# A change to a kernel

A Trainium2 kernel in raw Bass. Each change is traced through the code before it is run; then its result is given, and at the end why.

## The inputs

From the reference program:

~~~python
D_MODEL = 1024
BATCH = 1
SEQ = 2048
DEPTH = 1
CONV_WIDTH = 1024
CONV_KERNEL = 31
N_HEADS = 8
QK_NOPE_DIM = 128
QK_ROPE_DIM = 64
V_DIM = 128
Q_LORA_RANK = 256
KV_LORA_RANK = 256
ATTN_WIDTH = N_HEADS * V_DIM
ROPE_THETA = 10000.0
Q_BLOCK = 128
EPS = 1e-6
IN_SIZES = (
    CONV_WIDTH,
    CONV_WIDTH,
    CONV_WIDTH,
    Q_LORA_RANK,
    KV_LORA_RANK,
    QK_ROPE_DIM,
    ATTN_WIDTH,
    D_MODEL,
    D_MODEL,
)
IN_COLS = 3 * CONV_WIDTH + Q_LORA_RANK + KV_LORA_RANK + QK_ROPE_DIM + ATTN_WIDTH + 2 * D_MODEL
kernel_name = 'hybrid_conformer_mla_block'
_drawn_inputs = setup_inputs
def setup_inputs(seed: int = 0) -> dict:
    key = jax.random.key(seed)
    ks = jax.random.split(key, 24)
    f32 = jnp.float32
    def nrm(k, shape, fan_in, mult=1.0):
        return jax.random.normal(k, shape, f32) * (mult * fan_in ** -0.5)
    def gain(k, shape):
        return 1.0 + 0.02 * jax.random.normal(k, shape, f32)
    x = jax.random.normal(ks[0], (BATCH, SEQ, D_MODEL), f32)
    c = jax.random.normal(ks[1], (BATCH, D_MODEL), f32)
    offsets = jax.random.randint(ks[2], (BATCH, 1), 0, 2048, jnp.int32)
    positions = (offsets + jnp.arange(SEQ, dtype=jnp.int32)[None, :]).astype(jnp.int32)
    return {
        'x': x,
        'c': c,
        'positions': positions,
        'w_ada': nrm(ks[3], (DEPTH, D_MODEL, 3 * D_MODEL), D_MODEL, 0.5),
        'b_ada': 0.02 * jax.random.normal(ks[4], (DEPTH, 3 * D_MODEL), f32),
        'norm_w': gain(ks[5], (DEPTH, D_MODEL)),
        'w_in': nrm(ks[6], (DEPTH, D_MODEL, IN_COLS), D_MODEL),
        'conv_w': nrm(ks[7], (DEPTH, CONV_KERNEL, CONV_WIDTH), CONV_KERNEL),
        'conv_b': 0.02 * jax.random.normal(ks[8], (DEPTH, CONV_WIDTH), f32),
        'conv_ln_w': gain(ks[9], (DEPTH, CONV_WIDTH)),
        'conv_ln_b': 0.02 * jax.random.normal(ks[10], (DEPTH, CONV_WIDTH), f32),
        'w_conv_out': nrm(ks[11], (DEPTH, CONV_WIDTH, D_MODEL), CONV_WIDTH),
        'q_norm_w': gain(ks[12], (DEPTH, Q_LORA_RANK)),
        'w_uq': nrm(ks[13], (DEPTH, Q_LORA_RANK, N_HEADS * (QK_NOPE_DIM + QK_ROPE_DIM)), Q_LORA_RANK),
        'kv_norm_w': gain(ks[14], (DEPTH, KV_LORA_RANK)),
        'w_ukv': nrm(ks[15], (DEPTH, KV_LORA_RANK, N_HEADS * (QK_NOPE_DIM + V_DIM)), KV_LORA_RANK),
        'w_attn_out': nrm(ks[16], (DEPTH, ATTN_WIDTH, D_MODEL), ATTN_WIDTH),
        'w_out': nrm(ks[17], (DEPTH, D_MODEL, D_MODEL), D_MODEL),
        'final_norm_w': gain(ks[18], (D_MODEL,)),
    }
def setup_inputs(seed=0):
    import zlib
    import numpy as np
    out = dict(_drawn_inputs(seed))
    spreads = {}
    factors = {'b_ada': 8.0,
     'norm_w': 8.0,
     'conv_b': 28.959,
     'conv_ln_w': 39.264,
     'conv_ln_b': 39.882,
     'q_norm_w': 8.0,
     'w_uq': 5.661,
     'kv_norm_w': 8.0,
     'final_norm_w': 8.573}
    for name, (base, spread) in spreads.items():
        noise = np.random.default_rng([zlib.crc32(name.encode()), seed]).standard_normal(out[name].shape)
        drawn = base * np.exp(spread * noise) if base else spread * noise
        out[name] = __import__('jax').numpy.asarray(drawn.astype(out[name].dtype))
    for name, factor in factors.items():
        out[name] = (out[name] * factor).astype(out[name].dtype)
    return out
~~~

## The kernel

This version passes the check below. Parts that the changes do not touch are left out, as marked.

~~~python
from contextlib import ExitStack
import concourse.bass as bass
from concourse import mybir
ALU = mybir.AluOpType
ACT = mybir.ActivationFunctionType
AX = mybir.AxisListType
F32 = mybir.dt.float32
F32R = mybir.dt.float32r
BF16 = mybir.dt.bfloat16
I32 = mybir.dt.int32
P = 128
D = 1024
KT = D // P
S = 2048
TC = 512
NC_ = S // TC
TAPS = 31
H = 8
NOPE, ROPE, VD = 128, 64, 128
LAT = 256
LT = LAT // P
# ... lines 22 to 30 left out
KVH = NOPE + VD
# ... lines 32 to 34 left out
def split3(pe, out, wh, wl, xh, xl, first, last):
    pe.matmul(out, wh, xh, start=first, stop=False)
    pe.matmul(out, wh, xl, start=False, stop=False)
    return pe.matmul(out, wl, xh, start=False, stop=last)
class Kernel:
    def __init__(self, nc, ctx, ins, out):
# ... lines 41 to 45 left out
        self.q_norm_w, self.kv_norm_w, self.w_uq, self.w_ukv = (
            ins["q_norm_w"], ins["kv_norm_w"], ins["w_uq"], ins["w_ukv"])
# ... lines 48 to 51 left out
        self.ckv_dram = dram("ckv_dram", [2, P, LT, S], F32)
        self.kr_dram = dram("kr_dram", [2, ROPE, S], F32)
        self.trig_dram = dram("trig_dram", [P, S], F32)
        self.agate_dram = dram("agate_dram", [D, S], F32)
        self.bgate_dram = dram("bgate_dram", [D, S], F32)
# ... lines 57 to 59 left out
        self.z_dram = dram("z_dram", [D, S], F32)
        self.qlat_dram = dram("qlat_dram", [NC_, P, 2, LT, TC], F32)
        self.v_dram = dram("v_dram", [H * P, S // P, VD], F32)
# ... lines 63 to 65 left out
        sb = lambda n, s, d: ctx.enter_context(nc.sbuf_tensor(n, s, d))
# ... lines 67 to 74 left out
def front_phase(k):
    nc = k.nc
    PRE = 5
# ... lines 78 to 81 left out
    FUNC = {"glu": ACT.Sigmoid, "val": ACT.Copy, "ga": ACT.Sigmoid, "gb": ACT.Sigmoid,
            "agate": ACT.Silu, "bgate": ACT.Silu}
    PRE_COLS = [C_CQ, C_CQ + P, C_CKV, C_CKV + P, None]
    PAD = TAPS - 1
# ... lines 86 to 92 left out
    GCOLS = 128
    N_GATE = D // GCOLS
# ... lines 95 to 100 stand in the diff
    Z_AT = 8
    QB = TC // P
    TT = S // P
    ADA_J = 2 * D // TC
    KH = KT // 2
# ... lines 106 to 112 left out
    with ExitStack() as ctx:
        sb = lambda n, s, d: ctx.enter_context(nc.sbuf_tensor(n, s, d))
        sems = []
        def sem(name):
            sems.append(nc.alloc_semaphore(name))
            return sems[-1]
        raw = k.raw
        wada0 = sb("wada_gate", [P, KT, GCOLS], F32)
        w_hi = [sb(f"w_hi{i}", [P, KT, P], F32R) for i in range(2)]
        w_lo = [sb(f"w_lo{i}", [P, KT, P], F32R) for i in range(2)]
        u = sb("u", [P, PAD + S], F32)
        acc = sb("acc", [P, S], F32)
        sg = sb("sg", [P, S], F32)
        lat = sb("lat", [P, LT, S], F32)
        stage = lat[:, LT - 1, :].rearrange("p (c n) -> p c n", c=NC_)
        part = sb("part", [P, 2, LT, TC], F32)
# ... lines 129 to 135 left out
        ps = ctx.enter_context(nc.psum_tensor("ps_proj", [P, 2 * NC_, TC], F32))
# ... lines 137 to 146 left out
        z_conv, z_gate = z_buf[:Z_SLOTS], z_buf[Z_SLOTS:]
        chunk = lambda c: slice(c * TC, (c + 1) * TC)
        z_rows = lambda h: slice(h % H * P, (h % H + 1) * P)
        z_cols = lambda h: slice(h // H * ZW, (h // H + 1) * ZW)
        taps = lat[0:TAPS, 0, 0:D]
# ... lines 152 to 162 stand in the diff
        c_in = sem("c_in")
        params_in = sem("params_in")
# ... lines 165 to 182 left out
        raw_in = [sem(f"raw_in{i}") for i in range(2)]
        hi_made = sem("w_hi_made")
        lo_made = sem("w_lo_made")
        chunk_mm = sem("chunk_mm")
        chunk_out = sem("chunk_out")
        stored = sem("stored")
# ... lines 189 to 197 left out
        z_out = [sem(f"z_out{i}") for i in range(Z_SLOTS)]
        z_centred, z_scaled, z_silu, z_done = sem("z_centred"), sem("z_scaled"), sem("z_silu"), sem("z_done")
# ... lines 200 to 203 left out
        trig_out = sem("trig_out")
# ... lines 205 to 211 left out
        part_hi_out, part_lo_out = sem("part_hi_out"), sem("part_lo_out")
        kpe_step, kpe_read = sem("kpe_step"), sem("kpe_read")
        kr_split, kr_out = sem("kr_split"), sem("kr_out")
# ... lines 215 to 217 left out
        gate_mm = sem("gate_mm")
        gate_read = sem("gate_read")
# ... lines 220 to 237 stand in the diff
        def last_store(kind):
# ... lines 239 to 244 stand in the diff
            return w_hi[tile % 2], w_lo[tile % 2]
        def bank(tile, c):
            return tile % 2 * NC_ + c
        with nc.Block() as block:
            @block.sync
            def _(sp):
# ... lines 251 to 258 left out
                def tile_weights(tile):
                    slot = tile % 2
                    if tile == KEY:
                        for to, at, n in ((0, 0, ROPE), (ROPE, ROPE // 2, ROPE // 2), (ROPE + ROPE // 2, 0, ROPE // 2)):
                            sp.dma_start(raw[slot][:, :, to:to + n],
                                         w_in[:, :, C_KPE + at:C_KPE + at + n]).then_inc(raw_in[slot], 16)
                        return
                    kind, i = kind_of(tile)
                    col = PRE_COLS[tile] if tile < PRE else COLS[kind] + i * P
                    sp.dma_start(raw[slot][:], w_in[:, :, col:col + P]).then_inc(raw_in[slot], 16)
# ... lines 269 to 312 left out
                sp.dma_start(k.kr_dram[0], kr_hi.bitcast(F32)).then_inc(kr_out, 16)
# ... lines 314 to 316 left out
                sp.dma_start(k.kr_dram[1], ang[0:ROPE, :]).then_inc(kr_out, 16)
                sp.wait_ge(lo_made, 7)
                tile_weights(8)
# ... lines 320 to 330 stand in the diff
                            sp.dma_start(k.z_dram[z_rows(h), z_cols(h)], z_conv[h % Z_SLOTS]).then_inc(z_out[h % Z_SLOTS], 16)
                    if kind in OUTS:
                        sp.wait_ge(chunk_out, outs_before(tile) + NC_)
                        sp.dma_start(OUTS[kind][i * P:(i + 1) * P, :], lat[:, LT - 1, :]).then_inc(stored, 16)
                    ready = i if kind == "val" and i else H if tile == TAIL + 1 else 0
# ... lines 336 to 349 stand in the diff
                    act.wait_ge(raw_in[tile % 2], raw_need(tile))
                    if tile == 2:
                        act.wait_ge(h_lo_done, N_PIECE)
                    elif tile > 2:
                        act.wait_ge(chunk_mm, max(2, tile - 1) * NC_)
                    act.activation(weights(tile)[0][:], raw[tile % 2][:], ACT.Copy).then_inc(hi_made, 1)
# ... lines 356 to 445 left out
                def ln_roots():
                    for c in range(NC_):
                        act.wait_ge(ln_var_mm, c + 1)
                        act.activation(spread[:, chunk(c)], ps[:, c, :], ACT.Sqrt, bias=k.eps[:]).then_inc(ln_root, 1)
                def silu(h):
                    i, s = h % H, h % Z_SLOTS
                    act.wait_ge(z_scaled, h + 1)
# ... lines 453 to 459 stand in the diff
                            act.wait_ge(chunk_mm, mm_no(tile, c))
                            dst = sg[:, chunk(c)] if kind == "glu" else stage[:, c, :]
# ... lines 462 to 468 left out
                            act.activation(dst, ps[:, bank(tile, c), :], FUNC[kind]).then_inc(chunk_out, 1)
                        if tile == PRE and c == 1:
                            act.wait_ge(kpe_step, 6)
                            act.wait_ge(part_hi_out, 16 * NC_)
                            act.wait_ge(part_lo_out, 16 * NC_)
                            act.activation(kr_hi, ang[0:ROPE, :], ACT.Copy).then_inc(kr_split, 1)
                            hi_of(NC_)
# ... lines 476 to 486 stand in the diff
                            hi_of(n)
# ... lines 488 to 493 stand in the diff
                pool.memset(k.mask[:], 0.0).then_inc(consts, 1)
                pool.memset(k.mean_mat[:], 1.0 / D).then_inc(consts, 1)
# ... lines 496 to 510 left out
                def split_lo(tile):
                    pool.wait_ge(hi_made, tile + 1)
                    pool.tensor_tensor(weights(tile)[1][:], raw[tile % 2][:], weights(tile)[0][:].bitcast(F32),
                                       ALU.subtract).then_inc(lo_made, 1)
# ... lines 515 to 551 left out
                def load_z(h):
                    s = h % Z_SLOTS
                    if h >= Z_SLOTS:
                        pool.wait_ge(z_out[s], 16 * (h // Z_SLOTS))
                    pool.dma_start(z_conv[s], k.conv_dram[z_rows(h), z_cols(h)]).then_inc(z_in[s], 16)
                    pool.dma_start(z_gate[s], k.agate_dram[z_rows(h), z_cols(h)]).then_inc(z_in[s], 16)
                for tile in range(PRE + 1, N_TILES):
                    if tile == TAIL + 2:
                        pool.wait_ge(conv_out, 16 * H)
                        pool.wait_ge(stored, last_store("agate"))
                        pool.wait_ge(stats_done, H)
                        pool.wait_ge(ln_sum, NC_)
                    if tile >= TAIL + 2:
# ... lines 565 to 571 stand in the diff
                def invert_x(g):
                    s = ss[:, g * QB:(g + 1) * QB]
# ... lines 574 to 603 left out
                dve.tensor_scalar_add(gain[:], gain[:], 1.0).then_inc(ada_vec, 1)
                dve.wait_ge(ada_vec, 3)
# ... lines 606 to 612 stand in the diff
                    dve.tensor_tensor(lo, full[n % 2], hi.bitcast(F32), ALU.subtract).then_inc(h_lo_done, 1)
                    if n % QB == QB - 1 and n < TT - QB:
# ... lines 615 to 768 left out
                for h in range(N_Z):
                    if h % H == H // 2 and h // H + 1 < NC_:
                        invert(h // H + 1)
# ... lines 772 to 777 stand in the diff
                    kind, i = kind_of(tile)
                    if kind == "val":
                        pe.wait_ge(val_used, i * NC_ + c + 1)
                    elif kind == "key":
                        pe.wait_ge(kpe_read, c + 1)
                    else:
                        pe.wait_ge(chunk_out, out_no(tile, c))
                def ada_products(j):
                    pe.wait_ge(ada_step, KT * (j + 1))
                    for m in range(TC // P):
                        for h in range(2):
                            mm = pe.matmul(ps_ada[:, j * QB + m:j * QB + m + 1], ada_acc[j % 2][:, h, m * P:(m + 1) * P],
                                           k.mean_mat[:, 0:1], start=(h == 0), stop=(h == 1))
                    mm.then_inc(ada_mm, 1)
                def turn_x(n):
# ... lines 793 to 804 left out
                    for j in range(QB):
                        at = x_at[g * QB + j][:, t // 4, t % 4 * P:(t % 4 + 1) * P]
                        mm = pe.transpose(ps[:, b, j * P:(j + 1) * P], at, k.ident[:])
# ... lines 808 to 818 left out
                for t in range(KT):
                    mm = pe.transpose(ps_par[:, P + t * TAPS:P + (t + 1) * TAPS], taps[:, t * P:(t + 1) * P],
                                      k.ident[0:TAPS, 0:TAPS])
                mm.then_inc(params_t, 1)
                ada_products(2)
                ada_products(3)
                pe.wait_ge(lo_made, 2)
                for n in range(N_PIECE):
                    g, t = divmod(n, KT)
# ... lines 828 to 835 stand in the diff
                    if n == KT - 1:
# ... lines 837 to 854 left out
                def ln_means():
                    pe.wait_ge(stats_done, H)
                    for c in range(NC_):
                        bank_free(TAIL, c)
                        pe.matmul(ps[:, NC_ + c, :], k.mean_mat[:], mean[:, chunk(c)], start=True, stop=True).then_inc(ln_mm, 1)
                def ln_variances():
                    for c in range(NC_):
                        bank_free(TAIL + 1, c)
# ... lines 863 to 870 stand in the diff
                            mean_of(n)
# ... lines 872 to 875 left out
                        bank_free(tile - 2, c)
                        if tile == TAIL + 2:
# ... lines 878 to 887 stand in the diff
                                pe.wait_ge(chunk_out, out_no(3, c))
                                pe.matmul(ps[:, NC_ + c, n % 2 * GCOLS:(n % 2 + 1) * GCOLS], k.mean_mat[:], gate_acc[n % 2],
                                          start=True, stop=True).then_inc(gate_mm, 1)
                        if tile == TAIL + 1 and c == 1:
# ... lines 892 to 1004 stand in the diff
    half = ROPE // 2
    return [(k.head_raw[:, :, 0:QH], w_uq[:, :, 0:QH]),
            (k.head_raw[:, :, QH:QH + half], w_uq[:, :, NOPE + half:QH]),
            (k.head_raw[:, :, QH + half:QH + ROPE], w_uq[:, :, NOPE:NOPE + half]),
            (k.head_raw[:, :, 2 * P:3 * P], w_ukv[:, :, 0:NOPE])]
def attention_phase(k):
    nc = k.nc
    QB = TC // P
    ORDER = [0, 3, 1, 2]
    SCALE = float(NOPE + ROPE) ** -0.5
    RING = 5
    BLOCKS = [(g, b) for g in ORDER for b in range(QB)]
    TILES = [(g, j) for g in ORDER for j in range(QB * (g + 1))]
    N_CHUNK = sum(g + 1 for g, _ in BLOCKS)
# ... lines 1019 to 1021 left out
    SLOTS = 3
# ... lines 1023 to 1092 left out
    with ExitStack() as ctx:
        sb = lambda n, s, d: ctx.enter_context(nc.sbuf_tensor(n, s, d))
# ... lines 1095 to 1108 stand in the diff
        nbias = sb("nbias", [P, 16], F32)
        rsum = sb("rsum", [P, 16, NC_], F32)
        rinv = sb("rinv", [P, 16], F32)
        ps = ctx.enter_context(nc.psum_tensor("ps_ring", [P, RING, TC], F32))
        ps_t = ctx.enter_context(nc.psum_tensor("ps_t", [P, 2, TC], F32))
        ps_o = ctx.enter_context(nc.psum_tensor("ps_o", [P, TC], F32))
        raw_in = sem("head_w_in")
# ... lines 1116 to 1120 left out
        w_hi_made, w_lo_made = sem("head_w_hi"), sem("head_w_lo")
# ... lines 1122 to 1167 left out
        w_ukv = k.w_ukv.rearrange("o (t p) n -> p (o t) n", p=P)
        N_RAW = 4
        HALF = ROPE // 2
        with nc.Block() as block:
# ... lines 1172 to 1247 left out
                def project(e, at, n, prol):
                    kind, c = e
                    use = N_CHUNK + n
                    bank = ps[:, use % RING, :]
                    if prol:
                        if n >= RING:
                            pe.wait_ge(proj_free, n - RING + 1)
                    else:
                        ring_wait(at, use)
                    cols = {"QN": 0, "QR": P, "K": 2 * P}[kind]
                    w = slice(cols, cols + P)
                    if kind in ("QN", "QR"):
                        if kind == "QN":
                            pe.wait_ge(qlat_in[c % 2], (c // 2 + 1) * 16 if prol else at.i * 32 + (32 + (c // 2 + 1) * 16))
                        for t in range(LT):
                            mm = split3(pe, bank, wh[:, t, w], wl[:, t, w], qlat[c % 2][:, 0, t, :],
                                        qlat[c % 2][:, 1, t, :], t == 0, t == LT - 1)
                    else:
                        s = slice(c * TC, (c + 1) * TC)
                        for t in range(LT):
                            mm = split3(pe, bank, wh[:, t, w], wl[:, t, w], k.ckv_hi[:, t, s], k.ckv_lo[:, t, s],
                                        t == 0, t == LT - 1)
                    mm.then_inc(proj_mm, 1)
# ... lines 1271 to 1394 left out
            def _(dve):
                dve.sem_inc(t_lo, LO_CREDIT)
                dve.sem_inc(o_done, O_CREDIT)
                def run(ev, at, prol=False):
                    number = order_of(ev)
                    for kind, n in ev:
# ... lines 1401 to 1450 left out
                        elif kind == "E":
                            g, b = BLOCKS[n]
                            dve.wait_ge(exp_done, at.scores(chunk_no[n, g] + 1))
                            if g:
# ... lines 1455 to 1457 left out
                                src = rinv[:, n:n + 1]
                            else:
                                src = rsum[:, n, 0:1]
# ... lines 1461 to 1475 left out
                with dve.Fori(0, H - 1) as i:
                    run(body, At(i))
# ... lines 1478 to 1483 stand in the diff
                pool.sem_inc(pv_done, PV_CREDIT)
                def run(ev, at, prol=False):
                    for kind, n in ev:
                        if kind == "W":
                            pool.wait_ge(w_hi_made, at.i + 2)
                            pool.tensor_tensor(wl[:], raw[:], wh[:].bitcast(F32), ALU.subtract).then_inc(w_lo_made, 1)
# ... lines 1490 to 1511 left out
def output_phase(k):
    nc = k.nc
    N = NC_
    BANKS = 6
    SL = 3
    U_CONV, U_END = N * KT, 2 * N * KT
    PER = TC // P
    TT = S // P
# ... lines 1520 to 1523 left out
    with ExitStack() as ctx:
        sb = lambda n, s, d: ctx.enter_context(nc.sbuf_tensor(n, s, d))
        sem = lambda n: ctx.enter_context(nc.semaphore(n))
        sb("o_begun", [P, KT * TC * 3 + KT * P * 2], F32)
        ag = sb("o_ag", [P, KT, TC], F32)
        raw, v = k.o_raw, k.o_v
        w_hi, w_lo = sb("o_w_hi", [P, KT, D], F32R), sb("o_w_lo", [P, KT, D], F32R)
# ... lines 1531 to 1538 left out
        ps = ctx.enter_context(nc.psum_tensor("o_ps", [P, BANKS, TC], F32))
# ... lines 1540 to 1543 left out
        raw_in = [sem(f"o_raw_in{i}") for i in range(2)]
        hi_made, lo_made = sem("o_w_hi_made"), sem("o_w_lo_made")
# ... lines 1546 to 1563 left out
        chunk = lambda n: slice(n * TC, (n + 1) * TC)
# ... lines 1565 to 1569 left out
        with nc.Block() as block:
# ... lines 1571 to 1690 left out
                def split_hi(c, ts):
                    for t in ts:
                        act.wait_ge(v_in[t // HALF], 16 * (c + 1))
                        operand_hi(c, t, v)
# ... lines 1695 to 1715 left out
            def _(pool):
                def weight_lo(w, m):
                    pool.wait_ge(hi_made, w * KT + m + 1)
                    pool.tensor_tensor(w_lo[:, :, cols(m)], raw[m % 2][:], w_hi[:, :, cols(m)].bitcast(F32),
                                       ALU.subtract).then_inc(lo_made, 1)
                pool.sem_inc(lo_made, 1)
                for m in range(1, KT):
                    weight_lo(0, m)
                for m in range(KT):
                    weight_lo(1, m)
                for u in range(U_CONV, U_END):
                    n, m = divmod(u, KT)
                    s = u % SL
                    pool.wait_ge(g_in[s], g_count(u))
                    pool.wait_ge(bank_read, u + 1)
                    pool.tensor_tensor(y[s][:], y[s][:], yb[s][:], ALU.add).then_inc(y_added, 1)
                    if n == 2 * N - 1:
                        weight_lo(2, m)
                for i in range(TT):
                    pool.wait_ge(x_in[i % XS], 16 * (i // XS + 1))
                    pool.wait_ge(bank_read, U_END + FINAL.index((i, 1)) + 1)
                    pool.tensor_tensor(res[i % XS], res[i % XS], x[i % XS], ALU.add).then_inc(added, 1)
            @block.vector
            def _(dve):
# ... lines 1740 to 1763 left out
                for f, (i, half) in enumerate(FINAL):
# ... lines 1765 to 1773 left out
                        finished += 1
# ... lines 1775 to 1789 stand in the diff
            k.o_a0_hi = octx.enter_context(nc.sbuf_tensor("o_a0_hi", [P, KT, TC], F32R))
            k.o_a0_lo = octx.enter_context(nc.sbuf_tensor("o_a0_lo", [P, KT, TC], F32R))
# ... lines 1792 to 1814 stand in the diff
            output_phase(k)
_INS = ["x", "c", "positions", "w_ada", "b_ada", "norm_w", "w_in", "conv_w", "conv_b", "conv_ln_w", "conv_ln_b",
        "w_conv_out", "q_norm_w", "w_uq", "kv_norm_w", "w_ukv", "w_attn_out", "w_out", "final_norm_w"]
# ... lines 1818 to 1839 left out
~~~

## The check

Each version is built for the chip and then run in the instruction-level simulator with its race detector on. The run must end, and the outputs must be finite and agree with the reference within bounds. A version can fail by a data race, a semaphore race, a deadlock, NaN or inf, wrong values, a read of memory that it has not written, or a refusal by the build. The simulator fills memory that was never written with NaN and refuses most reads of bytes that still belong to an earlier tile.

## Change 1, to the kernel above

~~~diff
--- before.py
+++ after.py
@@ -95,6 +95,10 @@
     N_ANGLE = 9
     N_TILES = PRE + len(TILES)
     TAIL = PRE + H * len(KINDS)
+    LAST = N_TILES - 2
+    V_SLOTS = 3
+    V_BANKS = [4, 0, 5, 1, 6, 2, 7, 3]
+    HH = TC // VD
     Z_SLOTS = 6
     ZW = TC
     N_Z = NC_ * H
@@ -152,11 +156,11 @@
         junk = lat[:, 0, D:D + TC].bitcast(BF16).rearrange("p (a n) -> p a n", a=2)
         ada_acc = [lat[:, 1, i * 2 * TC:(i + 1) * 2 * TC].rearrange("p (h n) -> p h n", h=2) for i in range(2)]
         full = [wada0[:, i * KH:(i + 1) * KH, :].rearrange("p t n -> p (t n)") for i in range(2)]
-        wada_at = [[half[:, kh * KH:(kh + 1) * KH, chunk(c)] for kh in range(2)] for c in (1, 2) for half in k.under_h]
+        wada_at = [[half[:, kh * KH:(kh + 1) * KH, :] for kh in range(2)] for c in (1, 2) for half in k.under_h[c]]
         two = lambda a: a.rearrange("p (a n) -> p a n", a=2)
         spare = lambda b: [two(b[:, i * D:(i + 1) * D]) for i in range(2)]
-        last_chunk = lambda half: [half[:, 2 * i:2 * i + 2, chunk(NC_ - 1)] for i in range(QB)]
-        x_at = (spare(u[:, PAD:]) + spare(acc[:]) + last_chunk(k.under_h[0]) + last_chunk(k.under_h[1]) + spare(sg[:])
+        last_chunk = lambda half: [half[:, 2 * i:2 * i + 2, :] for i in range(QB)]
+        x_at = (spare(u[:, PAD:]) + spare(acc[:]) + last_chunk(k.under_h[-1][0]) + last_chunk(k.under_h[-1][1]) + spare(sg[:])
                 + spare(part[:].rearrange("p h t n -> p (h t n)")))
         ps_ada = ps[:, 3, 0:2 * KT]
         ps_par = ps[:, 7, :]
@@ -220,18 +224,31 @@
         gate_out = sem("gate_out")
         gate_step = sem("ada_gate_step")
         gate_begun = sem("ada_gate_begun")
+        last_out = [sem(f"last_out{i}") for i in range(NC_)]
+        wv_in = [sem(f"wv_in{i}") for i in range(2)]
+        ckv_in, head_in, next_in = sem("ckv_in"), sem("head_w_first_in"), sem("next_in")
+        wv_hi_made, wv_lo_made, head_hi_made = sem("wv_hi_made"), sem("wv_lo_made"), sem("head_w_first_hi")
+        v_mm = sem("v_mm")
+        v_done = [sem(f"v_done{half}") for half in range(2)]
+        v_out = [sem(f"v_out{i}") for i in range(V_SLOTS)]
         rows = [(R_C, KT, k.c), (R_NORM, KT, k.norm_w), (R_BADA, 3 * KT, k.b_ada), (R_CONVB, KT, k.conv_b),
                 (R_LNW, KT, k.conv_ln_w), (R_LNB, KT, k.conv_ln_b), (R_QN, LT, k.q_norm_w), (R_KVN, LT, k.kv_norm_w)]
         w_in = k.w_in.rearrange("o (t p) n -> p (o t) n", p=P)
         w_ada = k.w_ada.rearrange("o (t p) n -> p (o t) n", p=P)
         x_rows = k.x.rearrange("o (i p) (a n) -> (o i) p a n", p=P, a=2)
+        w_v = k.w_ukv.rearrange("o (t p) (h n) -> p (o t) h n", p=P, n=KVH)[:, :, :, NOPE:]
+        wv_raw = [r[:].rearrange("p t n -> p (t n)").rearrange("p (t n) -> p t n", n=TC) for r in raw]
         def kind_of(tile):
             return TILES[tile - PRE] if tile >= PRE else ("key", 0) if tile == KEY else ("latent", tile)
         def mm_no(tile, c):
+            if tile >= LAST:
+                return LAST * NC_ + 2 * c + tile - LAST + 1
             return 2 * c + tile + 1 if tile < 2 else tile * NC_ + c + 1
         def outs_before(tile):
             return NC_ * sum(kind_of(t)[0] not in ("val", "key") for t in range(tile))
         def out_no(tile, c):
+            if tile >= LAST:
+                return outs_before(LAST) + 2 * c + tile - LAST + 1
             return 2 * c + tile + 1 if tile < 2 else outs_before(tile) + c + 1
         def stores_before(tile):
             return sum(kind_of(t)[0] in OUTS for t in range(PRE, tile))
@@ -239,6 +256,13 @@
             return 16 * (1 + stores_before(PRE + TILES.index((kind, H - 1)) + 1))
         def raw_need(tile):
             return 16 * sum(3 if t == KEY else 1 for t in range(tile % 2, tile + 1, 2))
+        def copy_half(eng, copy, half):
+            for j in range(TT):
+                eng.wait_ge(v_mm, j * 2 + half + 1)
+                if j >= V_SLOTS:
+                    eng.wait_ge(v_out[j % V_SLOTS], 16 * (j // V_SLOTS))
+                copy(k.v_st[j % V_SLOTS][:, half * TC:(half + 1) * TC],
+                     ps[:, V_BANKS[(j * 2 + half) % len(V_BANKS)], :]).then_inc(v_done[half], 1)
         def weights(tile):
             if tile == 2:
                 return k.w2_hi, k.w2_lo
@@ -320,11 +344,10 @@
                 store_part(NC_ + 2)
                 store_part(NC_ + 3)
                 sp.sem_inc(stored, 16)
-                for tile in range(PRE + 2, N_TILES):
+                for tile in range(PRE + 2, LAST):
                     kind, i = kind_of(tile)
                     sp.wait_ge(lo_made, tile + 1)
-                    if tile + 2 < N_TILES:
-                        tile_weights(tile + 2)
+                    tile_weights(tile + 2)
                     if tile >= TAIL + 3:
                         for h in range(N_Z)[(tile - TAIL - 3) * Z_AT:(tile - TAIL - 2) * Z_AT]:
                             sp.wait_ge(z_done, h + 1)
@@ -336,14 +359,63 @@
                     if ready:
                         sp.wait_ge(conv_done, ready)
                         sp.dma_start(k.conv_dram[(ready - 1) * P:ready * P, :], acc[:]).then_inc(conv_out, 16)
+                def store_z(hs):
+                    for h in hs:
+                        sp.wait_ge(z_done, h + 1)
+                        sp.dma_start(k.z_dram[z_rows(h), z_cols(h)], z_conv[h % Z_SLOTS]).then_inc(z_out[h % Z_SLOTS], 16)
+                def store_last(c):
+                    for tile in (LAST, LAST + 1):
+                        n = 2 * c + tile - LAST
+                        i = kind_of(tile)[1]
+                        sp.wait_ge(chunk_out, out_no(tile, c))
+                        sp.dma_start(k.bgate_dram[i * P:(i + 1) * P, chunk(c)], stage[:, n % NC_, :]).then_inc(
+                            last_out[n % NC_], 16)
+                def next_load(to, src):
+                    sp.dma_start(to, src).then_inc(next_in, 16)
+                sp.wait_ge(lo_made, N_TILES)
+                for half in range(2):
+                    for t in range(LT):
+                        sp.dma_start(wv_raw[half][:, t, :].rearrange("p (h n) -> p h n", n=VD),
+                                     w_v[:, t, half * HH:(half + 1) * HH]).then_inc(wv_in[half], 16)
+                store_last(0)
+                sp.wait_ge(part_hi_out, 16 * 2 * NC_)
+                sp.wait_ge(part_lo_out, 16 * 2 * NC_)
+                sp.wait_ge(chunk_mm, mm_no(LAST + 1, 0))
+                for part_no, to in ((0, k.ckv_hi), (1, k.ckv_lo)):
+                    sp.dma_start(to[:].bitcast(F32), k.ckv_dram[part_no]).then_inc(ckv_in, 16)
+                store_z(range(24, 27))
+                store_last(1)
+                sp.wait_ge(trig_out, 16)
+                sp.wait_ge(chunk_mm, mm_no(LAST + 1, 1))
+                for to, src in first_weights(k):
+                    sp.dma_start(to, src).then_inc(head_in, 16)
+                for c in range(2):
+                    next_load(k.qlat[c][:].bitcast(F32), k.qlat_dram[c])
+                next_load(k.trig[:], k.trig_dram)
+                store_z(range(27, 30))
+                store_last(2)
+                store_z(range(30, N_Z))
+                store_last(3)
+                sp.wait_ge(kr_out, 32)
+                sp.wait_ge(chunk_mm, mm_no(LAST + 1, NC_ - 1))
+                for part_no, to in ((0, k.kr_hi2), (1, k.kr_lo2)):
+                    next_load(to[0:ROPE].bitcast(F32), k.kr_dram[part_no])
+                    next_load(to[ROPE:P].bitcast(F32), k.kr_dram[part_no])
+                v_rows = k.v_dram.rearrange("(h p) j n -> j p h n", p=P)
+                for j in range(TT):
+                    for half in range(2):
+                        sp.wait_ge(v_done[half], j + 1)
+                    sp.dma_start(v_rows[j], k.v_st[j % V_SLOTS][:].rearrange("p (h n) -> p h n", n=VD)).then_inc(
+                        v_out[j % V_SLOTS], 16)
                 for s in range(Z_SLOTS):
                     sp.wait_ge(z_out[s], 16 * len(range(s, N_Z, Z_SLOTS)))
                 sp.wait_ge(conv_out, 16 * H)
-                sp.wait_ge(stored, last_store("bgate"))
-                sp.wait_ge(part_hi_out, 16 * 2 * NC_)
-                sp.wait_ge(part_lo_out, 16 * 2 * NC_)
-                sp.wait_ge(kr_out, 32)
-                sp.wait_ge(trig_out, 16)
+                sp.wait_ge(stored, 16 * (1 + stores_before(LAST)))
+                for n in range(NC_):
+                    sp.wait_ge(last_out[n], 32)
+                sp.wait_ge(next_in, 16 * 7)
+                for s in range(V_SLOTS):
+                    sp.wait_ge(v_out[s], 16 * len(range(s, TT, V_SLOTS)))
             @block.scalar
             def _(act):
                 def split_hi(tile):
@@ -453,7 +525,11 @@
                     act.activation(z_conv[s], z_conv[s], ACT.Silu, scale=k.prm_t[:, R_LNW + i:R_LNW + i + 1],
                                    bias=k.prm_t[:, R_LNB + i:R_LNB + i + 1]).then_inc(z_silu, 1)
                 silu_at = [(TAIL + 2, 3)] + [(t, c) for t in range(TAIL + 3, N_TILES) for c in range(NC_) for _ in range(2)]
-                for tile in range(PRE, N_TILES):
+                def silu_all(tile, c):
+                    for h in range(N_Z):
+                        if silu_at[h] == (tile, c):
+                            silu(h)
+                for tile in range(PRE, LAST):
                     kind, i = kind_of(tile)
                     for c in range(NC_):
                         if kind != "val":
@@ -476,11 +552,8 @@
                             hi_of(NC_ + 1)
                         if tile == TAIL + 2 and c == 0:
                             ln_roots()
-                        for h in range(N_Z):
-                            if silu_at[h] == (tile, c):
-                                silu(h)
-                    if tile + 2 < N_TILES:
-                        split_hi(tile + 2)
+                        silu_all(tile, c)
+                    split_hi(tile + 2)
                     if tile == PRE:
                         for n in (NC_ + 2, NC_ + 3):
                             root(n)
@@ -488,6 +561,23 @@
                         act.wait_ge(part_lo_done, 2 * NC_)
                     if tile == TAIL + 1:
                         ln_means()
+                for n in range(2 * NC_):
+                    c, tile = n // 2, LAST + n % 2
+                    act.wait_ge(chunk_mm, mm_no(tile, c))
+                    if n < NC_:
+                        act.wait_ge(stored, 16 * (1 + stores_before(LAST)))
+                    else:
+                        act.wait_ge(last_out[n % NC_], 16)
+                    act.activation(stage[:, n % NC_, :], ps[:, bank(tile, c), :], FUNC["bgate"]).then_inc(chunk_out, 1)
+                    if n < NC_:
+                        silu_all(LAST, n)
+                    if n == 2 * NC_ - 3:
+                        for half in range(2):
+                            act.wait_ge(wv_in[half], 16 * LT)
+                            act.activation(k.wv_hi[half][:], wv_raw[half], ACT.Copy).then_inc(wv_hi_made, 1)
+                        act.wait_ge(head_in, 16 * 4)
+                        act.activation(k.wh[:], k.head_raw[:], ACT.Copy).then_inc(head_hi_made, 1)
+                copy_half(act, lambda to, src: act.activation(to, src, ACT.Copy), 0)
             @block.gpsimd
             def _(pool):
                 pool.memset(k.ident[:], 0.0).then_inc(consts, 1)
@@ -565,7 +655,9 @@
                         for h in range(N_Z)[Z_SLOTS + (tile - TAIL - 3) * Z_AT if tile > TAIL + 2 else 0:
                                             Z_SLOTS + (tile - TAIL - 2) * Z_AT]:
                             load_z(h)
-                    if tile + 2 < N_TILES:
+                            if h == (LAST - TAIL - 3) * Z_AT:
+                                split_lo(LAST + 1)
+                    if tile + 2 <= LAST:
                         split_lo(tile + 2)
             @block.vector
             def _(dve):
@@ -606,7 +698,7 @@
                 dve.tensor_tensor(gain[:], gain[:], k.prm_t[:, R_NORM:R_NORM + KT], ALU.mult).then_inc(ada_vec, 1)
                 for n in range(N_PIECE):
                     g, t = divmod(n, KT)
-                    hi, lo = (a[:, t, chunk(g)] for a in (k.h_hi, k.h_lo))
+                    hi, lo = (a[g][:, t, :] for a in (k.h_hi, k.h_lo))
                     dve.wait_ge(full_done, n + 1)
                     dve.tensor_copy(hi, full[n % 2]).then_inc(h_hi_done, 1)
                     dve.wait_ge(h_hi_done, n + 1)
@@ -772,6 +864,13 @@
                     if h + 1 < N_Z:
                         normalise_z(h + 1)
                     gate_z(h)
+                for half in range(2):
+                    dve.wait_ge(wv_hi_made, half + 1)
+                    dve.tensor_tensor(k.wv_lo[half][:], wv_raw[half], k.wv_hi[half][:].bitcast(F32),
+                                      ALU.subtract).then_inc(wv_lo_made, 1)
+                dve.wait_ge(head_hi_made, 1)
+                dve.tensor_tensor(k.wl[:], k.head_raw[:], k.wh[:].bitcast(F32), ALU.subtract)
+                copy_half(dve, lambda to, src: dve.tensor_copy(to, src), 1)
             @block.tensor
             def _(pe):
                 def bank_free(tile, c):
@@ -828,8 +927,8 @@
                     pe.wait_ge(h_lo_done, n + 1)
                     for tile in range(2):
                         wh, wl = weights(tile)
-                        mm = split3(pe, ps[:, bank(tile, g), :], wh[:, t, :], wl[:, t, :], k.h_hi[:, t, chunk(g)],
-                                    k.h_lo[:, t, chunk(g)], t == 0, t == KT - 1)
+                        mm = split3(pe, ps[:, bank(tile, g), :], wh[:, t, :], wl[:, t, :], k.h_hi[g][:, t, :],
+                                    k.h_lo[g][:, t, :], t == 0, t == KT - 1)
                         if t == KT - 1:
                             mm.then_inc(chunk_mm, 1)
                     held = n < KT and n >= KT - AHEAD
@@ -863,8 +962,13 @@
                         pe.wait_ge(ln_sum, c + 1)
                         pe.matmul(ps[:, c, :], k.mean_mat[:], spread[:, chunk(c)], start=True,
                                   stop=True).then_inc(ln_var_mm, 1)
-                for tile in range(2, N_TILES):
+                def project(tile, c):
                     wh, wl = weights(tile)
+                    for t in range(KT):
+                        mm = split3(pe, ps[:, bank(tile, c), :], wh[:, t, :], wl[:, t, :], k.h_hi[c][:, t, :],
+                                    k.h_lo[c][:, t, :], t == 0, t == KT - 1)
+                    mm.then_inc(chunk_mm, 1)
+                for tile in range(2, LAST):
                     pe.wait_ge(lo_made, tile + 1)
                     for c in range(NC_):
                         for n in MEANS.get((tile, c), ()):
@@ -878,10 +982,7 @@
                             pe.wait_ge(ln_mean, c + 1)
                         if tile == TAIL + 3:
                             pe.wait_ge(ln_root, c + 1)
-                        for t in range(KT):
-                            mm = split3(pe, ps[:, bank(tile, c), :], wh[:, t, :], wl[:, t, :], k.h_hi[:, t, chunk(c)],
-                                        k.h_lo[:, t, chunk(c)], t == 0, t == KT - 1)
-                        mm.then_inc(chunk_mm, 1)
+                        project(tile, c)
                         if tile == KEY:
                             for n in (2 * c, 2 * c + 1):
                                 pe.wait_ge(gate_step, KT * (n + 1))
@@ -892,113 +993,27 @@
                             ln_means()
                         if tile == TAIL + 2 and c == 1:
                             ln_variances()
-        nc.clear_and_free_semaphores(sems)
-        nc.all_engine_barrier()
-def value_phase(k):
-    nc = k.nc
-    V_BANKS = 8
-    SLOTS = 3
-    QB = TC // P
-    HALVES = H * VD // TC
-    HH = TC // VD
-    TT = S // P
-    with ExitStack() as ctx:
-        sb = lambda n, s, d: ctx.enter_context(nc.sbuf_tensor(n, s, d))
-        sem = lambda n: ctx.enter_context(nc.semaphore(n))
-        raw = [sb(f"wv_raw{i}", [P, LT, TC], F32) for i in range(HALVES)]
-        w_hi = [sb(f"wv_hi{i}", [P, LT, TC], F32R) for i in range(HALVES)]
-        w_lo = [sb(f"wv_lo{i}", [P, LT, TC], F32R) for i in range(HALVES)]
-        v = [sb(f"v_st{i}", [P, H * VD], F32) for i in range(SLOTS)]
-        ps = ctx.enter_context(nc.psum_tensor("ps_v", [P, V_BANKS, TC], F32))
-        raw_in = [sem(f"wv_in{i}") for i in range(HALVES)]
-        ckv_in = [sem(f"ckv_in{c}") for c in range(NC_)]
-        next_in = sem("next_in")
-        w_hi_made, w_lo_made = sem("wv_hi_made"), sem("wv_lo_made")
-        v_mm = sem("v_mm")
-        v_done = [sem(f"v_done{half}") for half in range(HALVES)]
-        head_in = sem("head_w_first_in")
-        head_hi_made = sem("head_w_first_hi")
-        v_out = [sem(f"v_out{i}") for i in range(SLOTS)]
-        w = k.w_ukv.rearrange("o (t p) (h n) -> p (o t) h n", p=P, n=KVH)[:, :, :, NOPE:]
-        def copy_half(eng, copy, half):
-            for j in range(TT):
-                eng.wait_ge(v_mm, j * HALVES + half + 1)
-                if j >= SLOTS:
-                    eng.wait_ge(v_out[j % SLOTS], 16 * (j // SLOTS))
-                copy(v[j % SLOTS][:, half * TC:(half + 1) * TC],
-                     ps[:, (j * HALVES + half) % V_BANKS, :]).then_inc(v_done[half], 1)
-        with nc.Block() as block:
-            @block.sync
-            def _(sp):
-                def latents(c):
-                    s = slice(c * TC, (c + 1) * TC)
-                    for part, to in ((0, k.ckv_hi), (1, k.ckv_lo)):
-                        sp.dma_start(to[:, :, s].bitcast(F32), k.ckv_dram[part, :, :, s]).then_inc(ckv_in[c], 16)
-                for half in range(HALVES):
+                for n in range(2 * NC_):
+                    c, tile = n // 2, LAST + n % 2
+                    if c == 0:
+                        pe.wait_ge(lo_made, tile + 1)
+                    bank_free(tile - 2, c)
+                    project(tile, c)
+                pe.wait_ge(ckv_in, 32)
+                for m in range(2 * TT):
+                    j, half = divmod(m, 2)
+                    if j == 0:
+                        pe.wait_ge(wv_lo_made, half + 1)
+                    if m < len(V_BANKS):
+                        pe.wait_ge(chunk_out, out_no(LAST + m % 2, m // 2))
+                    else:
+                        pe.wait_ge(v_done[half], j - len(V_BANKS) // 2 + 1)
+                    q = slice(j * P, (j + 1) * P)
                     for t in range(LT):
-                        sp.dma_start(raw[half][:, t, :].rearrange("p (h n) -> p h n", n=VD),
-                                     w[:, t, half * HH:(half + 1) * HH]).then_inc(raw_in[half], 16)
-                    latents(half)
-                for c in range(HALVES, NC_):
-                    latents(c)
-                n_next = 0
-                def load(to, src):
-                    sp.dma_start(to, src).then_inc(next_in, 16)
-                    return 1
-                v_rows = k.v_dram.rearrange("(h p) j n -> j p h n", p=P)
-                for j in range(TT):
-                    for half in range(HALVES):
-                        sp.wait_ge(v_done[half], j + 1)
-                    sp.dma_start(v_rows[j], v[j % SLOTS][:].rearrange("p (h n) -> p h n",
-                                                                      n=VD)).then_inc(v_out[j % SLOTS], 16)
-                    if j == 0:
-                        for to, src in first_weights(k):
-                            sp.dma_start(to, src).then_inc(head_in, 16)
-                    if j in (1, 2):
-                        n_next += load(k.qlat[j - 1][:].bitcast(F32), k.qlat_dram[j - 1])
-                    if j == 3:
-                        n_next += load(k.trig[:], k.trig_dram)
-                    if j == 4:
-                        n_next += load(k.kr_hi2[0:ROPE].bitcast(F32), k.kr_dram[0])
-                        n_next += load(k.kr_hi2[ROPE:P].bitcast(F32), k.kr_dram[0])
-                        n_next += load(k.kr_lo2[0:ROPE].bitcast(F32), k.kr_dram[1])
-                        n_next += load(k.kr_lo2[ROPE:P].bitcast(F32), k.kr_dram[1])
-                sp.wait_ge(next_in, 16 * n_next)
-                for s in range(SLOTS):
-                    sp.wait_ge(v_out[s], 16 * len(range(s, TT, SLOTS)))
-            @block.tensor
-            def _(pe):
-                for j in range(TT):
-                    if j % QB == 0:
-                        pe.wait_ge(ckv_in[j // QB], 32)
-                    for half in range(HALVES):
-                        m = j * HALVES + half
-                        if j == 0:
-                            pe.wait_ge(w_lo_made, half + 1)
-                        if m >= V_BANKS:
-                            pe.wait_ge(v_done[half], j - V_BANKS // HALVES + 1)
-                        q = slice(j * P, (j + 1) * P)
-                        for t in range(LT):
-                            mm = split3(pe, ps[:, m % V_BANKS, :], k.ckv_hi[:, t, q], k.ckv_lo[:, t, q],
-                                        w_hi[half][:, t, :], w_lo[half][:, t, :], t == 0, t == LT - 1)
-                        mm.then_inc(v_mm, 1)
-            @block.scalar
-            def _(act):
-                for half in range(HALVES):
-                    act.wait_ge(raw_in[half], 16 * LT)
-                    act.activation(w_hi[half][:], raw[half][:], ACT.Copy).then_inc(w_hi_made, 1)
-                copy_half(act, lambda to, src: act.activation(to, src, ACT.Copy), 0)
-                act.wait_ge(head_in, 16 * 4)
-                act.activation(k.wh[:], k.head_raw[:], ACT.Copy).then_inc(head_hi_made, 1)
-            @block.vector
-            def _(dve):
-                for half in range(HALVES):
-                    dve.wait_ge(w_hi_made, half + 1)
-                    dve.tensor_tensor(w_lo[half][:], raw[half][:], w_hi[half][:].bitcast(F32),
-                                      ALU.subtract).then_inc(w_lo_made, 1)
-                copy_half(dve, lambda to, src: dve.tensor_copy(to, src), 1)
-                dve.wait_ge(head_hi_made, 1)
-                dve.tensor_tensor(k.wl[:], k.head_raw[:], k.wh[:].bitcast(F32), ALU.subtract)
+                        mm = split3(pe, ps[:, V_BANKS[m % len(V_BANKS)], :], k.ckv_hi[:, t, q], k.ckv_lo[:, t, q],
+                                    k.wv_hi[half][:, t, :], k.wv_lo[half][:, t, :], t == 0, t == LT - 1)
+                    mm.then_inc(v_mm, 1)
+        k.front_sems = sems
 def first_weights(k):
     w_uq = k.w_uq.rearrange("o (t p) n -> p (o t) n", p=P)
     w_ukv = k.w_ukv.rearrange("o (t p) n -> p (o t) n", p=P)
@@ -1095,14 +1110,17 @@
         sem = lambda n: ctx.enter_context(nc.semaphore(n))
         qlat, raw, wh, wl = k.qlat, k.head_raw, k.wh, k.wl
         qn_hi, qn_lo = sb("qn_hi", [P, S], F32R), sb("qn_lo", [P, S], F32R)
-        kn_hi, kn_lo = sb("kn_hi", [P, S], F32R), sb("kn_lo", [P, S], F32R)
+        kn_hi = sb("kn_hi", [P, S], F32R)
+        pt_hi = [sb(f"pt_hi{i}", [P, TC], F32R) for i in range(2)]
+        sb("kr_begun", [P, 2 * S], F32)
+        kn_lo = sb("kn_lo", [P, S], F32R)
         qr = sb("qr", [P, S], F32R)
         v_hi, v_lo = sb("v_hi", [P, S // P, VD], F32R), sb("v_lo", [P, S // P, VD], F32R)
         ra = [sb(f"rope_a{i}", [ROPE, TC], F32) for i in range(2)]
         rb = sb("rope_b", [ROPE, TC], F32)
         v_raw = [sb(f"v_raw{i}", [P, QB, VD], F32) for i in range(2)]
         prob = sb("prob", [P, P_TILES * P], F32)
-        pt_hi = [sb(f"pt_hi{i}", [P, TC], F32R) for i in range(SLOTS)]
+        pt_hi += [sb(f"pt_hi{i}", [P, TC], F32R) for i in range(2, SLOTS)]
         pt_lo = [sb(f"pt_lo{i}", [P, TC], F32R) for i in range(SLOTS)]
         bg = sb("bg", [P, TC], F32)
         nmax = sb("nmax", [P, 16, NC_], F32)
@@ -1478,6 +1496,7 @@
                 run(last_body, At(H - 1))
             @block.gpsimd
             def _(pool):
+                nc.clear_and_free_semaphores(k.front_sems)
                 pool.sem_inc(w_hi_made, 1)
                 pool.sem_inc(w_lo_made, 1)
                 pool.sem_inc(t_done, T_CREDIT)
@@ -1775,15 +1794,27 @@
                     if f % KT == 3 and f // KT + 1 < N:
                         operand_lo(2 * N + f // KT + 1, range(KT))
                 finish(finished)
-PHASES = ("front", "value", "attn", "output")
+PHASES = ("front", "attn", "output")
+ATTN_HELD = 2 * LT * S + S + 2 * 2 * LT * TC + 3 * LT * 3 * P
 def build(nc, ins, out, phases=PHASES):
     with ExitStack() as ctx:
         k = Kernel(nc, ctx, ins, out)
         with ExitStack() as uctx:
-            k.under_h = [uctx.enter_context(nc.sbuf_tensor(f"under_h{i}", [P, KT, S], F32)) for i in range(2)]
+            k.under_h = [[uctx.enter_context(nc.sbuf_tensor(f"under_h{c}{i}", [P, KT, TC], F32)) for i in range(2)]
+                         for c in range(NC_)]
             k.w2_lo = uctx.enter_context(nc.sbuf_tensor("w2_lo", [P, KT, P], F32R))
             uctx.enter_context(nc.sbuf_tensor("under_raw1", [P, KT, P], F32))
             k.w2_hi = uctx.enter_context(nc.sbuf_tensor("w2_hi", [P, KT, P], F32R))
+        with ExitStack() as actx:
+            sb = lambda n, shape, d: actx.enter_context(nc.sbuf_tensor(n, shape, d))
+            k.ckv_hi, k.ckv_lo = sb("ckv_hi", [P, LT, S], F32R), sb("ckv_lo", [P, LT, S], F32R)
+            k.trig = sb("trig", [P, S], F32)
+            k.qlat = [sb(f"qlat{i}", [P, 2, LT, TC], F32R) for i in range(2)]
+            k.head_raw = sb("head_raw", [P, LT, 3 * P], F32)
+            k.wh, k.wl = sb("head_w_h", [P, LT, 3 * P], F32R), sb("head_w_l", [P, LT, 3 * P], F32R)
+            k.wv_hi, k.wv_lo = ([sb(f"wv_{part}{i}", [P, LT, TC], F32R) for i in range(2)] for part in ("hi", "lo"))
+            k.v_st = [sb(f"v_st{i}", [P, H * VD], F32) for i in range(3)]
+            k.kr_hi2, k.kr_lo2 = sb("kr_hi2", [P, S], F32R), sb("kr_lo2", [P, S], F32R)
         with ExitStack() as octx:
             k.o_v = octx.enter_context(nc.sbuf_tensor("o_v", [P, KT, TC], F32))
             k.o_raw = [octx.enter_context(nc.sbuf_tensor(f"o_raw{i}", [P, KT, P], F32)) for i in range(2)]
@@ -1792,23 +1823,14 @@
             k.o_w0_hi = octx.enter_context(nc.sbuf_tensor("o_w0_hi", [P, KT, P], F32R))
             k.o_w0_lo = octx.enter_context(nc.sbuf_tensor("o_w0_lo", [P, KT, P], F32R))
         with ExitStack() as hctx:
-            k.h_hi = hctx.enter_context(nc.sbuf_tensor("h_hi", [P, KT, S], F32R))
-            k.h_lo = hctx.enter_context(nc.sbuf_tensor("h_lo", [P, KT, S], F32R))
+            h = [[hctx.enter_context(nc.sbuf_tensor(f"h_{part}{c}", [P, KT, TC], F32R)) for part in ("hi", "lo")]
+                 for c in range(NC_)]
+            k.h_hi, k.h_lo = [a for a, _ in h], [b for _, b in h]
             k.raw = [hctx.enter_context(nc.sbuf_tensor(f"raw{i}", [P, KT, P], F32)) for i in range(2)]
             if "front" in phases:
                 front_phase(k)
         with ExitStack() as actx:
-            k.ckv_hi = actx.enter_context(nc.sbuf_tensor("ckv_hi", [P, LT, S], F32R))
-            k.ckv_lo = actx.enter_context(nc.sbuf_tensor("ckv_lo", [P, LT, S], F32R))
-            k.trig = actx.enter_context(nc.sbuf_tensor("trig", [P, S], F32))
-            k.qlat = [actx.enter_context(nc.sbuf_tensor(f"qlat{i}", [P, 2, LT, TC], F32R)) for i in range(2)]
-            k.head_raw = actx.enter_context(nc.sbuf_tensor("head_raw", [P, LT, 3 * P], F32))
-            k.wh = actx.enter_context(nc.sbuf_tensor("head_w_h", [P, LT, 3 * P], F32R))
-            k.wl = actx.enter_context(nc.sbuf_tensor("head_w_l", [P, LT, 3 * P], F32R))
-            k.kr_hi2 = actx.enter_context(nc.sbuf_tensor("kr_hi2", [P, S], F32R))
-            k.kr_lo2 = actx.enter_context(nc.sbuf_tensor("kr_lo2", [P, S], F32R))
-            if "value" in phases:
-                value_phase(k)
+            actx.enter_context(nc.sbuf_tensor("attn_begun", [P, ATTN_HELD], F32))
             if "attn" in phases:
                 attention_phase(k)
         if "output" in phases:
~~~

### Trace

1. The hunks in order.
- Constants `LAST`, `V_SLOTS`, `V_BANKS`, `HH`.
- `wada_at` and `x_at` index per-chunk `under_h[c][i]`.
- New semaphores, `w_v`, `wv_raw` over `raw`; `mm_no` and `out_no` interleave the last two tiles; `copy_half`.
- SP ends its loop at `LAST`, then stores, loads ckv, head weights, qlat, trig, kr, and stores v.
- Activation has a tail of eight steps, with the value splits inside it, then the value copies.
- Pool moves `split_lo(LAST + 1)` among the z loads.
- DVE uses `h_hi[g]` and gains value work; PE gains `project`, an interleaved tail and value products.
- `value_phase`, the front's semaphore clear and its barrier go; Pool clears `front_sems` in attention.
- Attention reorders tensors around `kr_begun`; `build` allocates the attention tensors at the bottom of SBUF before the h tensors.

2. SBUF overlay, in KiB per partition. One h chunk part is 8·512·4 = 16, so chunk c occupies 32c to 32c+32, hi then lo, and `under_h` matches it. From zero:
- ckv_hi 0–16, ckv_lo 16–32, trig 32–40, qlat 40–56;
- head_raw 56–59, wh 59–62, wl 62–65;
- wv_hi 65–73, wv_lo 73–81, v_st 81–93;
- kr_hi2 93–101, kr_lo2 101–109.

So wl straddles chunks 1 and 2, and kr_hi2 straddles chunks 2 and 3.

3. Is every overlay write after the last read of its chunk? PE runs (LAST,0), (LAST+1,0), (LAST,1) and so on. `mm_no` gives LAST·4+2c+tile−LAST+1, so step n counts LAST·4+n+1, and `mm_no(LAST + 1, c)` means chunk c is spent.
- ckv waits on c=0. trig, qlat and head_raw wait on c=1.
- Activation writes wv_hi and wh at n=5, after `mm_no(LAST + 1, 2)`, which covers chunk 2.
- DVE writes wv_lo after `wv_hi_made` and wl after `head_hi_made`, both behind that wait.
- v_st is written after `v_mm`, so after all projections. kr waits on `mm_no(LAST + 1, NC_ - 1)`.

Each straddle is covered by the later chunk's wait.

4. `wv_raw` reuses both weight staging buffers. `sp.wait_ge(lo_made, N_TILES)` follows the last subtraction, itself behind `hi_made`, so both readers are finished. Each half receives two DMAs and Activation waits for 32. Shapes agree: 1024 elements as 2 by 512, and four heads of 128.

5. Which number is `LAST`? The loop's z stores cover 8·(LAST−TAIL−3), and the tail starts at 24, so the code is consistent with LAST = TAIL+6. The tile list is left out; stores 24–31 and the silu table agree with that value. TAIL is 5 plus a multiple of 8, so LAST is odd and its banks are 4+c, while LAST+1 uses c. `V_BANKS` 4,0,5,1,… then names exactly the bank of step m, and `out_no(LAST + m % 2, m // 2)` is that bank's evacuation. For m=8, j=4, the wait is `v_done[0]` ≥ 1, the copy of j=0 from bank 4. For m=31, j=15, it is `v_done[1]` ≥ 12, the copy of j=11 from bank 3. The bank collision the Trainium skill describes on its PSUM page is avoided: a bank has one owner until its semaphore moves.

6. Could the moved `split_lo` deadlock? Pool in iteration TAIL+5 loads z 22, 23, 24, then waits `hi_made` ≥ LAST+2. Load 24 needs z 18 stored; SP stores 16–23 in its tile TAIL+5. Activation reaches `split_hi(LAST + 1)` after silus 23 and 24 at (TAIL+5,3), for which load 24 has already been issued. DVE normalises 24 before gating 23, and does not need load 25 for that. The raw load of LAST+1 is issued by SP at the head of that same tile, before the z stores. The wait `chunk_mm` ≥ LAST·4 needs only tile LAST−1. Placing the split after load 24 is what avoids a circle; the later loads resume after it. Tile LAST itself is split at Pool iteration TAIL+4, after loads 14–21, whose last needs z 15, stored in SP tile TAIL+4. No duplicate arises, since `tile + 2 <= LAST` stops there.

7. The tail's order. Activation n=0 does silus 25, 26; n=1 does 27, 28; n=2 does 29, 30; n=3 does 31. SP does `store_last(0)` (needs steps 0, 1), ckv, then z 24–26. z_done 27 needs normalise 27, whose load needs z 21, already stored. Silu 30 needs z 24 stored, which SP issues before `store_last(1)`; that one waits for step 3. Silu 31 needs z 25, stored too. At n=4 and n=5 `last_out[0]` and `last_out[1]` come from `store_last(0)`. At n=5 Activation waits for `head_in`; SP issues it after `store_last(1)` and chunk 1, neither needing more of Activation. z 27–29 need silu 29 and normalise 30, whose inputs exist. `store_last(2)` needs step 5's evacuation, incremented before the head wait. Step 6 uses `last_out[2]` and step 7 `last_out[3]`, both from `store_last(1)`. No cycle.

8. `stage` slots: the first four tail writes wait for `stored` at 16·(1+stores_before(LAST)), all whole-tile stores including the credit; the second four wait for 16 on their slot. A slot's second store is issued only after that, so two stores never share its count in flight, which the DMA page warns about.

9. DRAM readbacks: ckv and qlat follow both `part_*_out` at 128, trig follows `trig_out`, kr follows `kr_out` at 32. Completion semaphores are what the DMA page demands. `next_in` counts 2+1+4 = 7; `ckv_in` is 32; `head_in` is 64. All v stores, tail stores and z stores are awaited at the end.

10. v staging: both engines wait on `v_out[j % 3]` at 16·(j//3) before rewriting. At j=3 that is 16, j=0's store; at j=15 it is 80, j=12's store, the fifth in slot 0. SP waits on both `v_done` halves.

11. Attention layout: ATTN_HELD = 8192+2048+4096+2304 = 16640 words, 65 KiB. Then qn 65–81, kn_hi 81–89, two pt_hi 89–93, `kr_begun` 93–109. This is exactly kr's place, so nothing in attention lands on kr. `pt_hi +=` keeps the list order, and total size is unchanged.

12. The removed barrier: does attention start early? The passing front clears its semaphores straight after its Block, without a printed barrier before; that needs the Block's end to join engines, though its definition is not printed. The new clear stands in the next Block, whose semaphores were taken while the front's were still held, so no number is shared. Every new DMA increment is waited for before the front ends. The total semaphore count is in left-out lines; the printed names stay under the 256 on the core, of which some are reserved.

13. The early `wada_at` and `x_at` views keep their shapes, four k-tiles by 512 and two by 512, and alias the same h chunks as before.

14. Nothing found fails. The riskiest access is DVE's write to `k.wl`, which reaches into chunk 2 and is closed by `dve.wait_ge(head_hi_made, 1)` behind Activation's step 5. The remaining doubt is the semaphore clear inside attention and the hidden tile list. The forecast is a pass.

Verdict before the run: it passes the check (chance of passing: 83 in 100).

### Result

The version passed the check. It also gave the right result on a Trainium2 chip.

## Why change 1 passed

A near version deadlocked:

~~~text
DeadlockException: Deadlock detected!
simulate(): machine quiescent with 10 timeline(s) still parked — deadlock:
  Core 0: PL waits for ACT, ACT waits for DVE, DVE waits for PL.
  The program has branches, so an instruction said to be still to come may never run.
  Core 0: PL is stuck at I-1653 (TensorTensor, kernel.py:603): w_hi_made (Sem128) is 52 and must be >= 53. ACT I-1320 (Activation, kernel.py:427) would add 1, but comes 5 instructions after I-1311, where ACT is stuck.
[cut]
~~~

From that version to this one:

~~~diff
--- before.py
+++ after.py
@@ -647,6 +647,4 @@
                     pool.dma_start(z_gate[s], k.agate_dram[z_rows(h), z_cols(h)]).then_inc(z_in[s], 16)
                 for tile in range(PRE + 1, N_TILES):
-                    if tile == LAST - 1:
-                        split_lo(LAST + 1)
                     if tile == TAIL + 2:
                         pool.wait_ge(conv_out, 16 * H)
@@ -658,4 +656,6 @@
                                             Z_SLOTS + (tile - TAIL - 2) * Z_AT]:
                             load_z(h)
+                            if h == (LAST - TAIL - 3) * Z_AT:
+                                split_lo(LAST + 1)
                     if tile + 2 <= LAST:
                         split_lo(tile + 2)
~~~

The version holds at the place where Pool splits the last weight tile while it also feeds z loads. `w_hi_made` must be 53, so N_TILES is 53 and LAST is 51; with step 5's LAST = TAIL+6, TAIL is 45.

Pool's iteration for tile 50 loads z 22 to 29. Activation's tile 50 runs silus 17 to 24, two per chunk, and only then `split_hi(tile + 2)` for tile 52.

The near version called `split_lo(LAST + 1)` at the head of that iteration, when z 21 was the last load issued. Pool waited for `hi_made` to reach 53. Activation was stopped before that increment, likely in `silu(22)`, on `z_scaled`. The message has DVE waiting for Pool, and z 22 is the first z that Pool had not loaded. This is the message's circle of PL, ACT and DVE, with `w_hi_made` at 52.

Here `if h == (LAST - TAIL - 3) * Z_AT:` fires at h = 24, just after `load_z(h)`. All the z data up to silu 24 has then been requested. Load 24 itself needs only z 18 stored, and SP stores it without waiting for the split of tile 52. The deciding rule comes from the code: Pool's program order against `silu_at`; the message confirms it.

The trace in hindsight. The forecast was right. Step 6 decided it, with the same circle that the near version's run shows. 

Recounted: loads 22 to 29 in Pool's TAIL+5 iteration, z 18 as the fourth store of slot 0, 65 KiB for ATTN_HELD, `kr_begun` at 93–109, and value step 31 waiting for 12.

Step 5 inferred LAST = TAIL+6 because the tile list is left out; the message's 53 fits it. Step 12 rested on unprinted Block behaviour and an unprinted semaphore total. The passing run and the correct chip result settle that neither broke this build; neither proves the Block's joining rule.

To carry over. When a wait on another engine's product is moved within an in-order instruction stream that also issues loads, list every load which that engine must consume before producing the product, and check that the last of them is issued before the wait.
